# A change to a kernel

A Trainium2 kernel in Tile. Each change is traced through the code before it is run; then its result is given, and at the end why.

## The inputs

From the reference program:

~~~python
D_MODEL = 1024
BATCH = 1
SEQ = 512
DEPTH = 1
N_MEM = 256
EPS = 1e-6
GLA_HEADS = 4
GLA_DK = D_MODEL // 16
GLA_DV = D_MODEL // 8
GLA_RANK = 16
GLA_GATE_NORMALIZER = 16.0
GLA_CHUNK = 64
MOBA_HEADS = 4
MOBA_DH = D_MODEL // 16
MOBA_BLOCK = 256
MOBA_TOPK = 3
MOBA_QBLOCK = 128
MEM_HEADS = 4
MEM_DH = D_MODEL // 16
GLA_QK_W = GLA_HEADS * GLA_DK
GLA_V_W = GLA_HEADS * GLA_DV
MOBA_W = MOBA_HEADS * MOBA_DH
MEM_W = MEM_HEADS * MEM_DH
D_MIX = GLA_V_W + MOBA_W + MEM_W
IN_SPLITS = (GLA_QK_W, GLA_QK_W, GLA_V_W, GLA_V_W, GLA_RANK, MOBA_W, MOBA_W, MOBA_W, MEM_W)
D_IN = sum(IN_SPLITS)
N_GROUPS = 4
EXPERTS_PER_GROUP = 8
N_EXPERTS = N_GROUPS * EXPERTS_PER_GROUP
MOE_TOPK = 2
MOE_FF = D_MODEL // 2
MOE_BLOCK = 128
LRU_WIDTH = D_MODEL
LRU_BLOCKS = 16
LRU_BLOCK_W = LRU_WIDTH // LRU_BLOCKS
LRU_C = 8.0
CONV_W = 4
ATT_HEADS = 16
ATT_HEAD_DIM = 64
ATT_WIDTH = ATT_HEADS * ATT_HEAD_DIM
Q_BLOCK = 128
D_FF = 4 * D_MODEL
PLE_DIM = 256
NORM_EPS = 1e-6
def setup_inputs(seed=0):
    out = dict(first_inputs(seed))
    for name, value in second_inputs(seed + 1).items():
        if name != "x":
            out[name + "_2"] = value
    return out
def setup_inputs(seed=0):
    import zlib
    import numpy as np
    out = dict(_drawn_inputs(seed))
    spreads = {}
    factors = {'mem_norm_g': 8.0,
     'gla_out_norm_g': 9.52,
     'moba_q_norm_g': 8.0,
     'moba_k_norm_g': 8.0,
     'mem_q_norm_g': 8.0,
     'mem_k_norm_g': 8.0,
     'b_router_group': 25.015,
     'b_router_expert': 4.367,
     'norm_mix_g_2': 5.909,
     'b_rgate_2': 25.37,
     'b_igate_2': 21.732,
     'norm_mlp_g_2': 12.289,
     'norm_ple_g_2': 200.0,
     'norm_final_g_2': 22.829,
     'ffn_norm_g': 3.431,
     'conv_b_2': 3.933,
     'w_ple_gate_2': 21.968,
     'p_2': 8.0,
     'w_ple_2': 8.0}
    for name, (base, spread) in spreads.items():
        noise = np.random.default_rng([zlib.crc32(name.encode()), seed]).standard_normal(out[name].shape)
        drawn = base * np.exp(spread * noise) if base else spread * noise
        out[name] = jnp.asarray(drawn.astype(out[name].dtype))
    for name, factor in factors.items():
        out[name] = (out[name] * factor).astype(out[name].dtype)
    return out
~~~

## The kernel

This version passes the check below. Parts that the changes do not touch are left out, as marked.

~~~python
from contextlib import ExitStack
from itertools import chain
import concourse.bass as bass
import concourse.tile as tile
from concourse import mybir
from concourse.masks import make_identity
F32 = mybir.dt.float32
F32R = mybir.dt.float32r
BF16 = mybir.dt.bfloat16
U32 = mybir.dt.uint32
I32 = mybir.dt.int32
AF = mybir.ActivationFunctionType
ALU = mybir.AluOpType
AX = mybir.AxisListType
PSUM = bass.MemoryType.PSUM
P = 128
S = 512
D = 1024
NT = S // P
KD = D // P
# ... lines 21 to 24 left out
SLOTS = 64
FF = 512
# ... lines 27 to 32 left out
def _program(tc, nc, es, I, out):
    cp = es.enter_context(tc.tile_pool(name="cp", bufs=1))
    wp = es.enter_context(tc.tile_pool(name="wp", bufs=2))
    ap_ = es.enter_context(tc.tile_pool(name="ap_", bufs=20))
    cnt = [0]
    def nm(s):
        cnt[0] += 1
        return f"{s}_{cnt[0]}"
# ... lines 41 to 48 left out
    def a4(shape, dt=F32):
        return ap_.tile(shape, dt, tag="a", name=nm("a"))
    def bank(t, shape):
        return banks[t][0].tile(list(shape), F32, tag=t, name=nm(t))
    def mm(shape=(P, 512)):
        return bank("mm", shape)
    def sc(shape=(P, 512)):
        return bank("sc", shape)
    def pvb(shape=(P, 512)):
        return bank("pv", shape)
    def tr(shape=(P, 4, P)):
        return bank("tr" if "tr" in banks else "pv", shape)
    def b32(ap):
        return ap.bitcast(F32)
    psum(mm=3, sc=2, tr=2, pv=1)
# ... lines 64 to 71 left out
    def load_gains(names, r0):
# ... lines 73 to 75 left out
        for name, n in names:
            src = I[name][0]
            if n == 1:
                for j in range(2):
                    nc.sync.dma_start(raw[r:r + 1, 64 * j:64 * j + 64], src.unsqueeze(0))
# ... lines 81 to 83 left out
            if name == "conv_w_2":
                src = src.rearrange("k (c p) -> (k c) p", p=P)
            else:
                src = src.rearrange("(c p) -> c p", p=P)
            nc.sync.dma_start(raw[r:r + n, :], src)
# ... lines 89 to 102 left out
    def rstd_of(pool, ss, dim, eps=EPS):
        n = ss.shape[1]
# ... lines 105 to 109 left out
    def split(hi, lo, src, scale=1.0):
        i = nc.scalar.activation(hi, src, AF.Identity, scale=scale)
        if isinstance(scale, float) and scale == 1.0:
            nc.vector.tensor_tensor(lo, src, b32(hi), op=ALU.subtract)
        else:
            nc.vector.scalar_tensor_tensor(lo, src, scale, b32(hi), op0=ALU.mult, op1=ALU.subtract)
        return i
# ... lines 117 to 123 left out
    def mmul(ps, lhs, rhs, start, stop, more=False):
        i = nc.tensor.matmul(ps, lhs, rhs, start=start, stop=stop, skip_group_check=more).ins
        key = ps.tensor.name
        if start and key in last_of:
            tc.add_manual_dep(i, last_of[key], no_sync, reason="bank order")
        if stop:
            last_of[key] = i.name
        chained(i)
# ... lines 132 to 148 left out
    def mm3(ps, lh, ll, rh, rl, first, last, more=False):
        mmul(ps, lh, rh, first, False, more)
        mmul(ps, lh, rl, False, False, more)
        mmul(ps, ll, rh, False, last, more)
    def load_w(src):
        parts = src if isinstance(src, list) else [src]
        kk = parts[0].shape[0] // P
        n = sum(s_.shape[1] for s_ in parts)
        w = wp.tile([P, kk, n], F32, tag="w", name=nm("w"))
        n0 = 0
        for s_ in parts:
            n1 = n0 + s_.shape[1]
# ... lines 161 to 163 left out
    class Halves:
        def __init__(self, shape):
            self.t = [a4([P, 4, shape[2]], F32R) for _ in range(2)]
# ... lines 167 to 169 left out
    class Stream:
        def __init__(self, pool, srcs, n_half=0):
            self.pool, self.srcs, self.i, self.n_half = pool, srcs, 0, n_half
            self.raw, self.hl, self.todo, self.pool_too, self.own = [], [], [], (), {}
# ... lines 174 to 176 left out
        def ahead(self, n, parts=1):
            self.tick(99)
            while len(self.hl) <= min(n, len(self.srcs) - 1):
                self.load(len(self.hl))
                w = self.raw[len(self.hl)]
                if len(self.hl) < self.n_half:
                    wh, wl = Halves(w.shape), Halves(w.shape)
                elif len(self.hl) in self.own:
                    wh, wl = self.own[len(self.hl)]
                else:
                    wh = self.pool.tile(list(w.shape), F32R, tag="wh", name=nm("wh"))
                    wl = self.pool.tile(list(w.shape), F32R, tag="wl", name=nm("wl"))
# ... lines 189 to 194 left out
                n_k = w.shape[1] // parts
# ... lines 196 to 213 left out
    def evac(dst, src, scale=None):
        ev[0] += 1
        if ev[0] % 2:
            if scale is None:
                nc.vector.tensor_copy(dst, src)
            else:
                nc.vector.tensor_scalar(dst, src, scale, None, op0=ALU.mult)
        else:
            if scale is None:
                nc.scalar.activation(dst, src, AF.Copy)
            else:
                nc.scalar.activation(dst, src, AF.Identity, scale=scale)
    V = nc.vector
    hpool_cm = tc.tile_pool(name="hp1", bufs=2, side="right")
# ... lines 228 to 233 left out
    def t8(shape, dt=F32):
        return t1.tile(list(shape), dt, tag="t8", name=nm("t8"), bufs=6)
    def t2(shape, dt=F32):
        return t1.tile(list(shape), dt, tag="t2", name=nm("t2"), bufs=8)
# ... lines 238 to 240 left out
    def load_rows(src, n, c0=0):
        ts = []
        for c in range(c0, n):
            t = a4([P, D])
            nc.sync.dma_start(t, src[c * P:(c + 1) * P, :])
# ... lines 246 to 252 left out
    st = Stream(hp, [w_in[:, c:c + 256] for c in (0, 256, 512, 768, 1552, 1808, 2064, 1024, 1280, 2320)]
                + [w_kv[:, 0:256], w_kv[:, 256:512]]
                + [w_out[:, c:c + 256] for c in range(0, D, 256)] + [I["w_ple_2"][0]])
# ... lines 256 to 277 left out
    eight = [mm() for _ in range(3)] + [sc() for _ in range(2)] + [tr((P, S)) for _ in range(2)] + [pvb()]
    hT = [a4([P, 2, S], F32R) for _ in range(KD)]
    WK = 2
    ss0 = t1.tile([P, NT], F32, name="ss0")
    for c in range(NT):
# ... lines 283 to 287 left out
        if c % 2:
            cs = slice((c - 1) * P, (c + 1) * P)
            for k in range(KD):
                q0 = k % 2 * 256
                i_ = split(hT[k][:, 0, cs], hT[k][:, 1, cs], eight[c // 2 * 4 + k // 2][:, q0:q0 + 256],
                           scale=gc("attn_norm_g", k))
                if (c, k) == (1, WK):
                    lr_after = i_
        if c == 1:
            i_ = split(w_lrh, w_lrl, w_lr)
# ... lines 298 to 300 left out
    junk0 = t8([P, D])
# ... lines 302 to 305 left out
    rt0 = rstd_of(t1, ss0, D)
    rsq0 = t1.tile([P, NT], F32, name="rsq0")
    V.tensor_tensor(rsq0, rt0, rt0, op=ALU.mult)
# ... lines 309 to 341 left out
    def run(steps):
        for _ in steps:
            pass
    def fm1(consume):
        wh, wl = st.get(4)
        for m in range(2):
            ps = mm()
            for k in range(KD):
                mm3(ps, wh[:, k, m * P:(m + 1) * P], wl[:, k, m * P:(m + 1) * P],
                    hT[k][:, 0, :], hT[k][:, 1, :], k == 0, k == KD - 1)
# ... lines 352 to 355 left out
    def tm1(nch, consume, cc_hl):
        wh, wl = st.get(4)
        for c2 in range(nch // 2):
            ps = mm((P, 2, 256))
# ... lines 360 to 368 left out
    def h_hl(k, c):
        return hT[k][:, 0, c * P:(c + 1) * P], hT[k][:, 1, c * P:(c + 1) * P]
    lr_ps = mm()
    def lr(k):
        mm3(lr_ps[0:16, :], w_lrh[:, k, :], w_lrl[:, k, :], hT[k][:, 0, :], hT[k][:, 1, :], k == 0, k == KD - 1)
    expT, kinT, kenT = (a4([P, 2, S]) for _ in range(3))
# ... lines 375 to 383 left out
    def decay(m):
        gps_ = sc()
        mmul(gps_, w_gk[:, m * P:(m + 1) * P], lrT, start=True, stop=True)
# ... lines 387 to 389 left out
        act(ab, ab, AF.Exp, scale=-1.0)
        act(ab, ab, AF.Ln, bias=1.0)
        V.tensor_scalar(g16, gps_, bcol, 0.0, op0=ALU.add, op1=ALU.min)
        V.tensor_tensor(g16, g16, ab, op=ALU.subtract)
# ... lines 394 to 396 left out
        act(ec, cuf, AF.Exp, scale=1.0 / 16.0)
        act(g16, cuf, AF.Exp, scale=-1.0 / 16.0)
# ... lines 399 to 401 left out
        act(ke, ke, AF.Exp, scale=1.0 / 16.0)
# ... lines 403 to 409 left out
    for i, _ in enumerate(chain(fm1(lambda m, ps: q_ps.append(ps)), fm1(got_k))):
        if LR + i < KD:
            lr(LR + i)
        if i == RB[0]:
            rp = sc()
            mmul(rp, ones, dg.rearrange("p c t -> p (c t)"), True, True)
# ... lines 416 to 427 left out
    V.tensor_tensor(w_r, w_r, gffn.broadcast_to([P, KD, 36]), op=ALU.mult)
    w_rh = rp_.tile([P, KD, 36], F32R, name="w_rh")
    w_rl = rp_.tile([P, KD, 36], F32R, name="w_rl")
    split(w_rh, w_rl, w_r)
    iota64 = rp_.tile([P, SLOTS], F32, name="iota64")
    nc.gpsimd.iota(iota64, pattern=[[1, SLOTS]], base=1, channel_multiplier=0,
# ... lines 434 to 443 left out
    nc.gpsimd.iota(thr, pattern=[[SLOTS, 8]], base=SLOTS, channel_multiplier=0, allow_small_or_imprecise_dtypes=True)
# ... lines 445 to 447 left out
    mbq, mbk, mbv = (a4([P, NT, 256]) for _ in range(3))
# ... lines 449 to 451 left out
    def scaled(dst, ps, rtok, c2):
        for ci in range(2):
            c = 2 * c2 + ci
            evac(dst[:, c, :], ps[:, ci, :], scale=rtok[:, c:c + 1])
    def heads_normed(dst, ps, rtok, rsq, c2):
# ... lines 457 to 461 left out
        V.tensor_reduce(ss, sq, axis=AX.X, op=ALU.add)
# ... lines 463 to 468 left out
        def scale():
            V.tensor_tensor(d8, p8, rr.unsqueeze(2).broadcast_to([P, 8, 64]), op=ALU.mult)
        soon(6, scale)
# ... lines 472 to 476 left out
    def to_qz(qz, raw, pr, i):
# ... lines 478 to 480 left out
        for j in range(2):
            sl = slice(64 * j, 64 * j + 64)
            evac(qz[sl, pr, j, :], pt.rearrange("p c t -> p (c t)")[sl, :], scale=gqk[sl, i:i + 1])
# ... lines 484 to 488 left out
    memT, tiles = [], {"mbv": mbv}
# ... lines 490 to 492 left out
    def projections():
# ... lines 494 to 510 left out
        def mem_rows(k2):
# ... lines 512 to 516 left out
            for k in range(2):
                split(memT[k2][:, k, 0, :], memT[k2][:, k, 1, :], pt[:, k, :], scale=gc("mem_norm_g", 2 * k2 + k))
# ... lines 519 to 527 left out
        rtm = rstd_of(t1, ssm, D)
        rsqm = t1.tile([P, 2], F32, name="rsqm")
        V.tensor_tensor(rsqm, rtm, rtm, op=ALU.mult)
# ... lines 531 to 584 left out
    for n in range(7):
        c, par = n // 2, n % 2
        for m in range(2):
            ps = tr((P, P))
            for j in range(2):
                h = 2 * m + j
                mmul(ps[64 * j:64 * j + 64, :], kez[:, c, par, h * 64:(h + 1) * 64],
# ... lines 592 to 597 left out
    for c in range(NT):
        sl = slice(c * P, (c + 1) * P)
        pa = tr()
        for h in range(4):
            mmul(pa[:, h, :], kinT[:, h // 2, sl], qd[h // 2][:, h % 2, sl], start=True, stop=True)
        at = at_bufs[c % 2]
# ... lines 604 to 606 left out
        for h in range(4):
            mmul(po[:, h, :], at[:, h, :], gv[:, c, h * P:(h + 1) * P], start=True, stop=False)
            for par in range(2):
                n = 2 * c + par
                mmul(po[64 * par:64 * par + 64, h, :],
# ... lines 612 to 627 left out
    def weigh(u):
        (nk_of, scores, _, _, _), h, c = units[u]
        n = nk_of(c)
        src, sign = scores(h, c)
        mn = t1.tile([P, 1], F32, tag="mn", name=nm("mn"), bufs=4)
        if sign < 0:
            V.tensor_reduce(mn, src, axis=AX.X, op=ALU.min)
        else:
            V.tensor_reduce(mn, src, axis=AX.X, op=ALU.max)
# ... lines 637 to 639 left out
        act(p, src, AF.Exp, bias=mn, scale=float(sign), accum_out=rs)
        ri = t1.tile([P, 1], F32, tag="ri", name=nm("ri"), bufs=4)
        V.reciprocal(ri, rs)
        V.tensor_scalar(p, p, ri, None, op0=ALU.mult)
        ps_[u] = p
    def turn(u):
        (nk_of, _, _, kchunks, _), h, c = units[u]
# ... lines 647 to 653 left out
    def values(u):
        (nk_of, _, vname, kchunks, dst_k0), h, _ = units[u]
# ... lines 656 to 659 left out
        for b in range(kchunks):
            q0 = b * P if nk_of(0) == P else 0
            mmul(pv[0][64 * j:64 * j + 64, q0:], vtile[:, b, h * 64:(h + 1) * 64], PTs[u][:, b, q0:],
                 start=(b == 0), stop=(b == kchunks - 1))
        if j:
            m = a4([P, 2, S], F32R)
            split(m[:, 0, :], m[:, 1, :], pv[0])
            mixT[dst_k0 + h // 2] = m
    mqz, mkT = tiles["mqz"], tiles["mkT"]
    def moba_scores(h, c):
        n = (c + 1) * P
        ps = sc()
        mmul(ps[:, :n], mqz[:, h // 2, h % 2, c * P:(c + 1) * P], mkT[:, h // 2, :n], start=True, stop=True)
# ... lines 673 to 686 left out
    def wo_early():
        yield from proj
        for h in range(4):
# ... lines 690 to 693 left out
            split(m[:, 0, :], m[:, 1, :], pt.rearrange("p c t -> p (c t)"))
            mixT[h] = m
            yield 0.43
        for g, c2 in BEFORE:
            if c2 == 0:
                parts[g] = st.get(4)
            parts[g, c2] = mm((P, 2, 256))
            for ci in range(2):
                for _ in wo_part(parts[g, c2], *parts[g], 2 * c2 + ci, K1):
# ... lines 703 to 707 left out
    def mem_scores(h, c):
        cqz, ckT = tiles["cqz"], tiles["ckT"]
        ps = sc()
        mmul(ps[:, :N_MEM], cqz[:, h // 2, h % 2, c * P:(c + 1) * P], ckT[:, h // 2, :], start=True, stop=True)
# ... lines 712 to 735 left out
    wm_cm = tc.tile_pool(name="wm", bufs=7)
    wm = wm_cm.__enter__()
    pT = wm.tile([P, 2, 2, S], F32R, tag="wm", name="pT")
    st.own[len(st.srcs) - 1] = [wm.tile([P, 2, D], F32R, tag="wm", name=nm("wpl")) for _ in range(2)]
    rings = {"wm": wm, "w": wp, "wh": hp, "wl": hp}
    ring = ["wm"] * 4 + ["w"] * 2 + ["wh", "wl"] * 2 + ["wm"] * 3
    wi = [0]
    def wtile(shape):
        tag = ring[wi[0] % len(ring)]
        wi[0] += 1
        return rings[tag].tile(list(shape), F32, tag=tag, name=nm(tag))
    wg_d, wu_d, wd_d = I["w_gate"][0], I["w_up"][0], I["w_down"][0]
    def load_up(src, e, half):
        w = wtile([P, 4, FF])
        nc.sync.dma_start(w, src[e, half * 512:(half + 1) * 512, :].rearrange("(p k) f -> p k f", p=P))
        return w
    def load_down(e, half):
        w = wtile([P, 2, D])
        nc.sync.dma_start(w, wd_d[e].rearrange("(p k) f -> p k f", p=P)[:, 2 * half:2 * half + 2, :])
        return w
    def loads():
        gate, up_, down = (lambda e, h: load_up(wg_d, e, h)), (lambda e, h: load_up(wu_d, e, h)), load_down
        for e0 in range(0, N_EXPERTS, 4):
            for pr, fn in ((0, gate), (0, up_), (1, gate), (0, down), (1, up_), (1, down)):
                for half in range(2):
                    for e in range(2):
                        yield fn(e0 + 2 * pr + e, half)
    loads_ = loads()
    ahead = [next(loads_) for _ in range(4)]
    dr_cm = tc.tile_pool(name="dr", bufs=1, space=bass.MemoryType.DRAM)
    dr = dr_cm.__enter__()
    emb_d = dr.tile([P, NT, D], F32, name="emb_d")
# ... lines 768 to 772 left out
    def rms1():
        ss1t = tm.tile([P, NT], F32, name="ss1t", bufs=1)
        V.tensor_reduce(ss1t, ss1, axis=AX.X, op=ALU.add)
        norm.append(rstd_of(tm, ss1t, D))
    def got_o(g, c2, ps):
        xx = xt[g][:, 2 * c2:2 * c2 + 2, :]
        V.tensor_tensor(xx, xx, ps, op=ALU.add)
        def post():
# ... lines 781 to 793 left out
            xr[:] = [tm.tile([P, 2, 256], F32R, tag=t, name=nm("xr"), bufs=b) for t, b in (("ohT", 2), (("sg", "hT")[c2], 1))]
# ... lines 795 to 820 left out
    def turn_p():
        for k in range(2):
# ... lines 823 to 825 left out
            split(pT[:, k, 0, :], pT[:, k, 1, :], pt.rearrange("p c t -> p (c t)"))
    MARKS = {16: (5, 11), 4: (3,), (3, 0): (5, 11), (3, 1): (4, 7, 10)}
    for g, c2 in [(0, 0), (0, 1), (1, 1), (1, 0), (2, 0), (2, 1), (3, 0), (3, 1)]:
        if g not in parts:
            parts[g] = st.get(2 if g == 3 else 4)
        ps = parts.get((g, c2)) or mm((P, 2, 256))
# ... lines 832 to 835 left out
        n = sum(len(ks) for _, ks in todo)
        i = 0
        for c, ks in todo:
            for _ in wo_part(ps, *parts[g], c, ks):
# ... lines 840 to 848 left out
            pin = load_w(I["p_2"][0, 0])
    wh_p, wl_p = st.get()
    def embed():
        for c in range(NT):
            cs = slice(c * P, (c + 1) * P)
            e = a4([P, D])
            for h in range(2):
                hs = slice(512 * h, 512 * h + 512)
                pp = (mm, sc)[h]()
                for k in range(2):
                    mm3(pp, pT[:, k, 0, cs], pT[:, k, 1, cs], wh_p[:, k, hs], wl_p[:, k, hs], k == 0, k == 1)
                    if k == 0:
                        yield
                nc.scalar.activation(e[:, hs], pp, AF.Copy)
                if h:
                    nc.gpsimd.dma_start(emb_d[:, c, :], e)
                yield
    emb_ = embed()
    def embed_some(n):
        for _ in range(n):
            next(emb_, None)
    EM = (0, 2, 1, 99)
    embed_some(EM[0])
    for f in posts:
        f()
        embed_some(EM[1])
    r1, = norm
    ltT = tm.tile([36, S], F32, tag="ohT", name="ltT", bufs=2)
    lp = tr()
    V.tensor_copy(ltT, lt_ps[0:36, :])
    for c in range(NT):
        tpose(lp[:, c, 0:36], ltT[:, c * P:(c + 1) * P], ident[0:36, 0:36])
    embed_some(EM[2])
    def rt(shape, dt=F32):
        n = nm("rt")
        return tm.tile([P] + list(shape), dt, tag=n, name=n, bufs=1)
    L = rt([4, 36])
    V.tensor_tensor(L, lp[:, :, 0:36], r1.unsqueeze(2).broadcast_to([P, 4, 36]), op=ALU.mult)
    V.tensor_tensor(L, L, b_r.unsqueeze(1).broadcast_to([P, 4, 36]), op=ALU.add)
    def first_max(v, n):
        m = rt([4])
        V.tensor_reduce(m, v, axis=AX.X, op=ALU.max)
        t = rt([4, n])
        V.tensor_tensor(t, v, m.unsqueeze(2).broadcast_to([P, 4, n]), op=ALU.is_equal)
        V.tensor_tensor(t, t, rev8[:, 0:n].unsqueeze(1).broadcast_to([P, 4, n]), op=ALU.mult)
        f = rt([4])
        V.tensor_reduce(f, t, axis=AX.X, op=ALU.max)
        V.tensor_tensor(t, t, f.unsqueeze(2).broadcast_to([P, 4, n]), op=ALU.is_equal)
        return m, t
    lg = L[:, :, 0:4]
    gm, ohg = first_max(lg, 4)
    ohg4 = ohg.unsqueeze(3).broadcast_to([P, 4, 4, 8])
    lem = rt([4, 4, 8])
    V.tensor_tensor(lem, L[:, :, 4:36].rearrange("p c (g e) -> p c g e", e=8), ohg4, op=ALU.mult)
    le = rt([4, 8])
    V.tensor_reduce(le, lem.rearrange("p c g e -> p c e g"), axis=AX.X, op=ALU.add)
    m1, oh1 = first_max(le, 8)
    le2 = rt([4, 8])
    V.scalar_tensor_tensor(le2, oh1, NEG, le, op0=ALU.mult, op1=ALU.add)
    m2, oh2 = first_max(le2, 8)
    sel = rt([4, 8])
    V.tensor_tensor(sel, oh1, oh2, op=ALU.add)
    Mb = rt([4, 32], BF16)
    V.tensor_tensor(Mb.rearrange("p c (g e) -> p c g e", e=8), sel.unsqueeze(2).broadcast_to([P, 4, 4, 8]), ohg4, op=ALU.mult)
    embed_some(EM[3])
    rk = tr((P, 4, 32))
    Mb2 = Mb.rearrange("p c e -> p (c e)")
    rk2 = rk.rearrange("p c e -> p (c e)")
    mmul(rk2, tri_b, Mb2, True, False)
    for s_ in range(1, 4):
        mmul(rk2[:, 32 * s_:], ones_b, Mb2[:, :128 - 32 * s_], False, s_ == 3)
    cn = tr((P, 32))
    for c in range(NT):
        mmul(cn, ones_b, Mb[:, c, :], c == 0, c == NT - 1)
    embed_some(99)
    pe_chain.clear()
    rsel = rt([4, 32])
    for e_ in (slice(0, 4), slice(4, 32)):
        V.scalar_tensor_tensor(rsel[:, :, e_], rk[:, :, e_], 1.0, Mb[:, :, e_], op0=ALU.add, op1=ALU.mult)
# ... lines 928 to 939 stand in the diff
                        mmul(ps[:, kk, :], xl[half, c // 2][:, c % 2, k0 + kk, :], oh[:, c, :], False, c == NT - 1)
                k = half * 4 + k0
                V.tensor_tensor(X[:, k0:k0 + per, :], ps,
                                gffn4[:, k:k + per].unsqueeze(2).broadcast_to([P, per, nsl]), op=ALU.mult)
            XT.append(X)
            yield
    class Experts:
        def __init__(self, XT, s0, ne, wg, wu, wd, oh_pair, g_of):
            self.XT, self.s0, self.ne, self.n = XT, s0, ne, ne * SLOTS
            self.wg, self.wu, self.wd, self.oh, self.g_of = wg, wu, wd, oh_pair, g_of
            self.rows = []
        def _up(self, ps, w, ks):
            for k in ks:
                for e in range(self.ne):
                    s0 = self.s0 + 64 * e
                    mmul(ps[64 * e:64 * e + 64, :], self.XT[k // 4][:, k % 4, s0:s0 + 64], w()[e][k // 4][:, k % 4, :],
                         k == 0, k == KD - 1)
        def gate(self, ks=range(KD)):
            if ks[0] == 0:
                self.gps = mm()
            self._up(self.gps, self.wg, ks)
        def prepare(self):
            n, ne = self.n, self.ne
            self.ohT = tm.tile([P, S], F32R, tag="ohT", name=nm("ohT"), bufs=2)
            tp = tr()
            for c in range(NT):
                tpose(tp[0:n, c, :], b32(self.oh[:, c, :]))
            nc.scalar.activation(self.ohT[0:n], tp[0:n].rearrange("p c t -> p (c t)"), AF.Copy)
            self.wsl = tm.tile([P, 2], F32, tag="wsl", name=nm("wsl"), bufs=3)
            wps = tr((P, 8))
            for c in range(NT):
                mmul(wps[0:n, 0:2 * ne + 2], self.oh[:, c, :], self.g_of(c), c == 0, c == NT - 1)
            V.tensor_reduce(self.wsl[0:n, 1:2], wps[0:n, 2 * ne:2 * ne + 2], axis=AX.X, op=ALU.add)
            for e in range(ne):
                sl = slice(64 * e, 64 * e + 64)
                V.tensor_reduce(self.wsl[sl, 0:1], wps[sl, 2 * e:2 * e + 2], axis=AX.X, op=ALU.add)
        def up(self):
            self.ups = mm()
            self._up(self.ups, self.wu, range(KD))
        def hidden(self):
            n, rsl = self.n, self.wsl[0:self.n, 1:2]
            self.sg = tm.tile([P, FF], F32, tag="sg", name=nm("sg"), bufs=1)
            by_chunk = lambda t: t[0:n].rearrange("p (j k) -> p k j", k=4)
            sg = self.sg[0:n].rearrange("p (k j) -> p k j", k=4)
            act(sg, by_chunk(self.gps), AF.Silu, scale=rsl)
            V.scalar_tensor_tensor(sg, by_chunk(self.ups), rsl, sg, op0=ALU.mult, op1=ALU.mult)
        def turn(self):
            n = self.n
            tp = tr()
            for f in range(4):
                tpose(tp[:, f, 0:n], self.sg[0:n, f * P:(f + 1) * P], ident[0:n, 0:n])
            self.hT = tm.tile([P, 4, P], F32, tag="hT", name=nm("hT"), bufs=1)
# ... lines 992 to 1009 stand in the diff
                        mmul(ps, x.rows[m // 4][0:x.n, t, ms], x.ohT[0:x.n], i + t == 0, i == len(xs) - 1 and t == 1)
                xx = x1T[m // 2][:, m % 2, :]
                V.tensor_tensor(xx, xx, ps, op=ALU.add)
                if after:
                    after(m)
            return f
        return [add(m) for m in range(KD)]
    it = rt([1])
    V.memset(it, 0.0)
    def overflow():
        pick, t32 = rt([32]), rt([32])
        V.tensor_tensor(pick, incl, it.broadcast_to([P, 32]), op=ALU.is_gt)
        V.tensor_tensor(t32, excl, it.broadcast_to([P, 32]), op=ALU.is_le)
        V.tensor_tensor(pick, pick, t32, op=ALU.mult)
        V.tensor_tensor(t32, e_iota, pick, op=ALU.mult)
        ef, ei = rt([1]), rt([1], I32)
        V.tensor_reduce(ef, t32, axis=AX.X, op=ALU.add)
        V.tensor_copy(ei, ef)
        V.tensor_tensor(t32, excl, pick, op=ALU.mult)
        b0 = rt([1])
        V.tensor_reduce(b0, t32, axis=AX.X, op=ALU.add)
        V.tensor_tensor(b0, it, b0, op=ALU.subtract)
        V.tensor_scalar(b0, b0, float(SLOTS), float(SLOTS), op0=ALU.mult, op1=ALU.add)
        t4 = rt([4, 32])
        pk = pick.unsqueeze(1).broadcast_to([P, 4, 32])
        rc, gcl = rt([4]), rt([4])
        V.tensor_tensor(t4, rsel, pk, op=ALU.mult)
        V.tensor_reduce(rc, t4, axis=AX.X, op=ALU.add)
        V.tensor_tensor(rc, rc, b0.broadcast_to([P, 4]), op=ALU.subtract)
        V.tensor_tensor(t4, G, pk, op=ALU.mult)
        V.tensor_reduce(gcl, t4, axis=AX.X, op=ALU.add)
        g2 = rt([4, 4], F32R)
        for i, t in ((0, gcl), (2, r1)):
            V.tensor_copy(g2[:, :, i], t)
            V.tensor_tensor(g2[:, :, i + 1], t, b32(g2[:, :, i]), op=ALU.subtract)
        oh = a4([P, NT, SLOTS], F32R)
# ... lines 1046 to 1070 stand in the diff
        x.prepare()
        x.up()
# ... lines 1073 to 1079 stand in the diff
    def l8():
        n = nm("l8")
        return tm.tile([P, 8], F32, tag=n, name=n, bufs=1)
    la_abs, sps, s2, pol = l8(), l8(), l8(), l8()
    coef = cp.tile([P, 8], F32, name="coef")
    nc.scalar.activation(la_abs, lam, AF.Abs)
    act(la_abs, la_abs, AF.Exp, scale=-1.0)
    V.tensor_scalar(s2, la_abs, 2.0, None, op0=ALU.add)
    V.reciprocal(s2, s2)
    V.tensor_tensor(sps, la_abs, s2, op=ALU.mult)
    V.tensor_tensor(s2, sps, sps, op=ALU.mult)
    V.memset(pol, 1.0 / 17.0)
    for n in (15, 13, 11, 9, 7, 5, 3, 1):
        V.tensor_tensor(pol, pol, s2, op=ALU.mult)
        V.tensor_scalar(pol, pol, 1.0 / n, None, op0=ALU.add)
    V.tensor_tensor(pol, pol, sps, op=ALU.mult)
    V.tensor_scalar(coef, lam, -1.0, 0.0, op0=ALU.mult, op1=ALU.max)
    V.scalar_tensor_tensor(coef, pol, 2.0, coef, op0=ALU.mult, op1=ALU.add)
    V.tensor_scalar(coef, coef, 8.0, None, op0=ALU.mult)
    hp2_cm = tc.tile_pool(name="hp2", bufs=2, side="right")
    w2 = I["w_in_2"][0]
    ORDER = [("qk", 0), ("v", 0), ("qk", 1), ("v", 1), ("qk", 2), ("qk", 3), ("qk", 4), ("v", 2), ("qk", 5), ("qk", 6),
             ("v", 3), ("qk", 7)]
    GATES = (((), (0,)), ((), (1,)), ((), ()), ((2,), (3,)))
    def plan2():
        def cols(src, n0):
            return src[:, n0:n0 + 256]
        p = []
        for b in range(4):
            for i in range(2):
                p.append(cols(w2, i * D + 256 * b))
                p += [cols(w2, 5 * D + 256 * m) for m in GATES[b][i]]
        p += [cols(I["w_br_lru_2"][0], 256 * g) for g in range(4)]
        for t, n in ORDER:
            if t == "v":
                p.append(cols(w2, 4 * D + 256 * n))
            else:
                p.append([w2[:, q * D + P * n:q * D + P * n + P] for q in (2, 3)])
        p += [cols(w2, 6 * D + 256 * g) for g in range(4)]
        p += [cols(I["w_br_att_2"][0], 256 * g) for g in range(4)]
        p += [cols(I["w_out_2"][0], 256 * g) for g in range(4)]
        up, down = I["w_mlp_up_2"][0], I["w_mlp_down_2"][0]
        ups = [[cols(up, q * D + 256 * g) for g in range(4)] for q in range(4)]
        downs = [[cols(down[q * D:(q + 1) * D, :], 256 * g) for g in range(4)] for q in range(4)]
        p += ups[0]
        for q in range(1, 4):
            p += ups[q] + downs[q - 1]
        p += downs[3]
        p += [cols(I["w_ple_gate_2"][0], 256 * g) for g in range(4)]
        return p
    st = Stream(None, plan2(), n_half=1)
    xT = x1T
    def xch(m):
        return xT[m // 2][:, m % 2, :]
    def scale_row(gname, m, new=a4):
        h = new([P, 2, S], F32R)
        split(h[:, 0, :], h[:, 1, :], xch(m), scale=gc(gname, m))
        return h
    xg, adds, sq2 = [], [], []
    def square_row(m):
        if m == 0:
            sq2[:] = [a4([P, 2, S]), a4([P, 2, S])]
        t = sq2[0][:, 0, :] if m == 0 else (sq2[0][:, 1, :], sq2[1][:, 0, :], sq2[1][:, 1, :])[m % 3]
        nc.scalar.activation(t, xch(m), AF.Square)
        if m:
            nc.gpsimd.tensor_tensor(sq2[0][:, 0, :], sq2[0][:, 0, :], t, op=ALU.add)
    def squares_to(m):
        if m:
            square_row(m - 1)
        if m == KD - 1:
            square_row(m)
    def row_done(m):
        xg.append(scale_row("norm_mix_g_2", m))
        squares_to(m)
    def one_hot(q):
        oh = a4([P, NT, 4, SLOTS], F32R)
        for c in [slice(i, i + 1) for i in range(NT)] if q == 0 else [slice(0, NT)]:
            sh = [P, c.stop - c.start, 4, SLOTS]
            made = V.tensor_tensor(oh[:, c], rsel[:, c, 4 * q:4 * q + 4].unsqueeze(3).broadcast_to(sh),
                            iota64.unsqueeze(1).unsqueeze(1).broadcast_to(sh), op=ALU.is_equal)
        return oh, made
    oh, made = one_hot(0)
# ... lines 1162 to 1164 left out
    behind(V.tensor_tensor(eg, lg, gm.unsqueeze(2).broadcast_to([P, 4, 4]), op=ALU.subtract))
    act(eg, eg, AF.Exp)
    pg = rt([4])
    V.tensor_reduce(pg, eg, axis=AX.X, op=ALU.add)
    ed = rt([4])
    behind(V.tensor_tensor(ed, m2, m1, op=ALU.subtract))
    act(ed, ed, AF.Exp)
    wa, wb = rt([4]), rt([4])
    V.scalar_tensor_tensor(wa, ed, 1.0, pg, op0=ALU.add, op1=ALU.mult)
    V.reciprocal(wa, wa)
    V.tensor_tensor(wb, wa, ed, op=ALU.mult)
    gw, gw2 = rt([4, 8]), rt([4, 8])
    V.tensor_tensor(gw, oh1, wa.unsqueeze(2).broadcast_to([P, 4, 8]), op=ALU.mult)
    V.tensor_tensor(gw2, oh2, wb.unsqueeze(2).broadcast_to([P, 4, 8]), op=ALU.mult)
    V.tensor_tensor(gw, gw, gw2, op=ALU.add)
    G = rt([4, 32])
    V.tensor_tensor(G.rearrange("p c (g e) -> p c g e", e=8), gw.unsqueeze(2).broadcast_to([P, 4, 4, 8]), ohg4, op=ALU.mult)
    Ghl = rt([4, 16, 6], F32R)
    G2 = G.rearrange("p c (n e) -> p c n e", e=2)
    rb16 = r1.unsqueeze(2).broadcast_to([P, 4, 16])
    V.tensor_copy(Ghl[:, :, :, 0:4:2], G2)
    V.tensor_tensor(Ghl[:, :, :, 1:4:2], G2, b32(Ghl[:, :, :, 0:4:2]), op=ALU.subtract)
    behind(V.tensor_copy(Ghl[:, :, :, 4], rb16))
    V.tensor_tensor(Ghl[:, :, :, 5], rb16, b32(Ghl[:, :, :, 4]), op=ALU.subtract)
    ov = tm.tile([P, 32, 8], F32, tag="junk", name="ov", bufs=1)
    behind(V.tensor_tensor(ov, cnt_e.unsqueeze(2).broadcast_to([P, 32, 8]), thr.unsqueeze(1).broadcast_to([P, 32, 8]), op=ALU.is_gt))
    ex = rt([32])
    V.tensor_reduce(ex, ov, axis=AX.X, op=ALU.add)
    incl = rt([32])
    V.tensor_tensor_scan(incl, ones[:, 0:32], ex, 0.0, op0=ALU.mult, op1=ALU.add)
    excl = rt([32])
    V.tensor_tensor(excl, incl, ex, op=ALU.subtract)
    n_ex = rt([1], I32)
    V.tensor_copy(n_ex, incl[:, 31:32])
    N_PAIRS = N_EXPERTS // 2
    groups = {}
    def weights(g):
        while len(groups) <= min(g + 2, 3 * N_PAIRS - 1):
            while len(ahead) < 4:
                ahead.append(next(loads_))
            groups[len(groups)] = [[ahead[e], ahead[2 + e]] for e in range(2)]
            del ahead[:4]
        return groups[g]
    def pair(p, XT, oh):
        g0, j = 6 * (p // 2), p % 2
        wg, wu, wd = [lambda g=g0 + i: weights(g) for i in ((0, 1, 3), (2, 4, 5))[j]]
        ohf = oh.rearrange("p c e s -> p c (e s)")
        sl = slice(2 * j * SLOTS, (2 * j + 2) * SLOTS)
        return Experts(XT, sl.start, 2, wg, wu, wd, ohf[:, :, sl], lambda c: Ghl[:, c, p, :])
    pe_chain.append(None)
    XT = []
    x = pair(0, XT, oh)
    for i, _ in enumerate(dispatch(oh.rearrange("p c e s -> p c (e s)"), 4 * SLOTS, XT)):
        x.gate(range(4 * i, 4 * i + 4))
    x.prepare()
    for p in range(N_PAIRS):
        last = p == N_PAIRS - 1
        if p % 2 == 0:
            nxt = pair(p + 1, XT, oh)
            fill = [lambda: nxt.gate(range(4)), lambda: nxt.gate(range(4, KD))]
        elif not last:
            oh, _ = one_hot(p // 2 + 1)
            XT = []
            nxt = pair(p + 1, XT, oh)
            rows_ = dispatch(oh.rearrange("p c e s -> p c (e s)"), 4 * SLOTS, XT)
            fill = [lambda: next(rows_), lambda: next(rows_)]
        else:
            rest = sums([before])
            fill = [lambda: [f() for f in rest[:4]], lambda: [f() for f in rest[4:]]]
        x.up()
        x.hidden()
        fill[0]()
        x.turn()
        fill[1]()
        if last:
            st.ahead(0)
            st.load(1)
        x.down()
        if not last:
            if p % 2:
                nxt.gate()
                for f in sums([before, x]):
                    f()
                if p == N_PAIRS - 3:
                    pe_chain.clear()
# ... lines 1250 to 1256 stand in the diff
    adds = sums([x], row_done)
    pe_chain.clear()
    for f in adds:
        f()
    hpool_cm.__exit__(None, None, None)
    wm_cm.__exit__(None, None, None)
    hp2 = hp2_cm.__enter__()
    st.pool = hp2
    tm_cm.__exit__(None, None, None)
    rp_cm.__exit__(None, None, None)
    psum(mm=4, sc=2, pv=2)
    a2_cm = tc.tile_pool(name="a2", bufs=4)
    a2p = a2_cm.__enter__()
    sm_cm = tc.tile_pool(name="sm", bufs=1)
    sm = sm_cm.__enter__()
    def rms_cols():
        ps = tr((P, NT))
        for c in range(NT):
            mmul(ps[:, c:c + 1], sq2[0][:, 0, c * P:(c + 1) * P], ones[:, 0:1], True, True)
        sst = sm.tile([P, NT], F32, tag="sst", name=nm("sst"), bufs=1)
        V.tensor_copy(sst, ps)
        rt_ = rstd_of(sm, sst, D)
        dg = sq2[0][:, 1, :]
        V.tensor_tensor(dg.rearrange("p (c t) -> p c t", t=P), ident.unsqueeze(1).broadcast_to([P, NT, P]),
                        rt_.unsqueeze(2).broadcast_to([P, NT, P]), op=ALU.mult)
        return rt_, dg
    def rms_row(dg):
        rp = tr((P, S))
        mmul(rp, ones, dg, True, True)
        rb = sm.tile([P, S], F32, tag="rb", name=nm("rb"), bufs=1)
        V.tensor_copy(rb, rp)
        return rb
    def rms_between(steps):
        for i, _ in enumerate(steps):
            if i == 3:
                rt_, dg = rms_cols()
            if i == 11:
                rb = rms_row(dg)
        return rt_, rb
    late = []
    def later(n, fn):
        late.append([n, fn])
    def tick_late():
        for e in late:
            e[0] -= 1
        due = [e for e in late if e[0] == 0]
        late[:] = [e for e in late if e[0] > 0]
        for e in due:
            e[1]()
    def fm_both(rows, new=mm):
        wh, wl = st.get(2)
        st.tick(2)
        pss = [new(), new()]
        for k in range(KD):
            for m in range(2):
                mm3(pss[m], wh[:, k, m * P:(m + 1) * P], wl[:, k, m * P:(m + 1) * P],
                    rows[k][:, 0, :], rows[k][:, 1, :], k == 0, k == KD - 1)
        return pss
    def tm_steps(nch, consume, cc_hl, fine=False):
        wh, wl = st.get(4 if fine else 1)
        for c2 in range(nch // 2):
            ps = mm((P, 2, 256))
            for ci in range(2):
                for k in range(KD):
                    h, l = cc_hl(k, 2 * c2 + ci)
                    mm3(ps[:, ci, :], h, l, wh[:, k, :], wl[:, k, :], k == 0, k == KD - 1)
                    if fine and k % 4 == 3:
                        st.tick()
                    if fine and (ci, k) != (1, KD - 1):
                        yield 0.5
            consume(c2, ps)
            yield 0.5
    def fm_pair(*a):
        for _ in fm_steps(*a):
            pass
    def fm_steps(rows, consume, fine=False):
        wh, wl = st.get(4 if fine else 1)
        for m in range(2):
            ps = mm()
# ... lines 1336 to 1348 left out
    for i, n in enumerate(("w_rgate_2", "w_igate_2")):
        src = I[n][0].rearrange("(m j) c d -> j c m d", j=2)
        for j in range(2):
            nc.sync.dma_start(bd[64 * j:64 * j + 64, :, i, :], src[j])
# ... lines 1353 to 1362 left out
    eg_t = [a2p.tile([P, 2, S], F32, tag="a2", name=nm("eg")) for _ in range(4)]
# ... lines 1364 to 1369 left out
    def lru(b):
# ... lines 1371 to 1401 left out
        def rest():
            act(th, la, AF.Tanh)
            act(la, la, AF.Exp, scale=-1.0)
# ... lines 1405 to 1421 left out
        def rest3():
            for i in range(2):
# ... lines 1424 to 1426 left out
                split(y[:, 0, :], y[:, 1, :], th[:, i, :])
# ... lines 1428 to 1458 left out
    psum(mm=2, sc=3, tr=2, pv=1)
    tp_cm = tc.tile_pool(name="at", bufs=1)
    at = tp_cm.__enter__()
# ... lines 1462 to 1478 left out
    yatt = [a4([P, 2, S]) for _ in range(4)]
    HALF = [slice(0, 64), slice(64, 128)]
    kts, vts = {}, {}
    def got_qk(hp_):
        def f(i, ps):
            qf = at.tile([P, S], F32, tag="qf", name=nm("qf"), bufs=1)
            if i == 0:
                assert hp_ < 2 or 8 * (hp_ - 1) - 1 in sps_
                V.scalar_tensor_tensor(qf, ps, 0.125, rb, op0=ALU.mult, op1=ALU.mult)
                for e in range(2):
                    qq, ql = qqs[hp_ % 2][e], qls[hp_ % 2][e]
                    own, oth = HALF[e], HALF[1 - e]
                    nc.scalar.activation(qq[own, :], qf[own, :], AF.Copy)
                    nc.sync.dma_start(b32(qq[oth, :]), b32(qq[own, :]))
                    nc.gpsimd.tensor_tensor(ql[own, :], qf[own, :], b32(qq[own, :]), op=ALU.subtract)
            else:
                V.tensor_tensor(qf, ps, rb, op=ALU.mult)
                kts[hp_] = []
                for e in range(2):
                    kt = at.tile([P, S], F32R, tag="kt", name=nm("kt"), bufs=4)
                    own, oth = HALF[e], HALF[1 - e]
                    nc.scalar.activation(kt[own, :], qf[own, :], AF.Copy)
                    nc.gpsimd.tensor_tensor(kt[oth, :], qf[own, :], b32(kt[own, :]), op=ALU.subtract)
                    kts[hp_].append(kt)
        return f
    def got_v2(g):
        vts[2 * g], vts[2 * g + 1] = a4([P, NT, 4, 64], F32R), a4([P, NT, 4, 64], F32R)
        def f(c2, ps):
            for ci in range(2):
                c = 2 * c2 + ci
                for j in range(2):
                    v = vts[2 * g + j][:, c, :, :]
                    src = ps[:, ci, j * P:(j + 1) * P].rearrange("p (e d) -> p e d", d=64)
                    split(v[:, 0::3, :], v[:, 1:3, :], src, scale=rtok[:, c:c + 1])
# ... lines 1513 to 1516 left out
    live, sps_, pvs = {}, {}, {}
    def scores(u):
# ... lines 1519 to 1521 left out
        ps = sc()
        kt = kts[hp_][e][:, 0:max(n, 256)]
        mmul(ps[:, 0:max(n, 256)], qqs[hp_ % 2][e][:, cs], kt, True, False)
        mmul(ps[:, 0:max(n, 256)], qls[hp_ % 2][e][:, cs], kt, False, False)
        mmul(ps[:, cs], ident_b, negm, False, True)
# ... lines 1527 to 1529 left out
        act(ab, ab, AF.Exp, scale=-1.0)
        act(ab, ab, AF.Ln, bias=1.0)
        V.scalar_tensor_tensor(ab, z, 0.0, ab, op0=ALU.max, op1=ALU.add)
        su = at.tile([P, S], F32, tag="su", name=nm("su"), bufs=2)[:, 0:n]
        V.tensor_tensor_scan(su[:, ::-1], ab[:, ::-1], ab[:, ::-1], 0.0, op0=ALU.add, op1=ALU.max)
        V.tensor_tensor(su, z, su, op=ALU.subtract)
# ... lines 1536 to 1553 left out
        live[u] = ah
    def values(u):
# ... lines 1556 to 1562 left out
        for t in range(2):
            mmul(pv[:, q0:], v, live[u][:, t, :n], kc == 3 and t == 0, kc == 0 and t == 1, True)
        if kc == 0:
            own, oth = HALF[e], HALF[1 - e]
            y = yatt[hp_ // 2][own, hp_ % 2, :]
            nc.scalar.activation(y, pv[oth, :], AF.Copy)
            V.tensor_tensor(y, pv[own, :], y, op=ALU.add)
# ... lines 1570 to 1587 left out
    for _ in fm_steps(xg, got_qk(0)):
        pass
    for _ in tm_steps(NT, got_v2(0), xg_hl):
# ... lines 1591 to 1594 left out
    for _ in fm_steps(xg, got_qk(1), fine=True):
# ... lines 1596 to 1626 left out
    psum(mm=6, pv=2)
    xp_cm = tc.tile_pool(name="xp", bufs=8)
    xp = xp_cm.__enter__()
    def x4(shape, dt):
        return xp.tile(shape, dt, tag="xp", name=nm("xp"))
# ... lines 1632 to 1639 left out
    for m in range(KD):
        y = x4([P, 2, S], F32R)
        split(y[:, 0, :], y[:, 1, :], yatt[m // 2][:, m % 2, :])
        yah.append(y)
    merged = []
    def got_br2(m0):
        def f(j, ps):
# ... lines 1647 to 1650 left out
            split(y[:, 0, :], y[:, 1, :], t)
# ... lines 1652 to 1669 left out
    gfin = fp.tile([P, D], F32, name="gfin")
# ... lines 1671 to 1673 left out
    def mlp_up(q):
        nonlocal rb
        hid = []
        def got(j, ps):
# ... lines 1678 to 1681 left out
            split(h[:, 0, :], h[:, 1, :], t)
            hid.append(h)
        for g in range(4):
            if q == 0 and g == 0:
                pss = fm_both(xg)
                _, rb = rms_between(fm_steps(xg, lambda j, ps: pss.append(ps), fine=True))
                for i in range(4):
                    got(i, pss[i])
            elif q or g > 1:
                fm_pair(xg, got)
# ... lines 1692 to 1701 left out
    emb = [a4([P, D]) for _ in range(NT)]
# ... lines 1703 to 1707 left out
    for g in range(4):
        gs = slice(g * 256, (g + 1) * 256)
        wh, wl = st.get()
        gps_ = []
        for ks in (range(5), range(5, KD)) if g == 0 else (range(KD),):
            for c in range(NT):
                cs = slice(c * P, (c + 1) * P)
                if ks[0] == 0:
                    gps_.append(mm((P, 256)))
# ... lines 1717 to 1722 left out
        if g == 0:
            rtok, _ = rms_cols()
            for c in range(NT):
                t = a4([P, D])
# ... lines 1727 to 1732 left out
            def finish(g, c, gp):
                gs = slice(g * 256, (g + 1) * 256)
                s_ = fp.tile([P, 256], F32, tag="s_", name=nm("s_"), bufs=3)
                act(s_, gp, AF.Sigmoid, scale=rtok[:, c:c + 1])
# ... lines 1737 to 1742 left out
                if g == 2:
                    V.tensor_reduce(s3[:, c:c + 1], ss[:, c, 0:3], axis=AX.X, op=ALU.add)
                    V.tensor_scalar(s3[:, c:c + 1], s3[:, c:c + 1], 1.0 / D, EPS, op0=ALU.mult, op1=ALU.add)
            def last(c):
                xx = x_[c]
                rr = rstd_of(fp, ss[:, c, 3:4], D, s3[:, c:c + 1])
# ... lines 1749 to 1754 left out
                else:
                    nc.scalar.activation(xx[:, 0:512], xx[:, 0:512], AF.Copy, scale=rr)
# ... lines 1757 to 1776 left out
def kernel(**inputs):
# ... lines 1778 to 1782 left out
    for name in _INS:
        a = _np.ascontiguousarray(inputs[name])
        arrays[f"in_{name}_dram"] = a
        aps[name] = nc.dram_tensor(f"in_{name}_dram", a.shape, mybir.dt.from_np(a.dtype), kind="ExternalInput").ap()
    out = nc.dram_tensor("out_0_dram", (1, S, D), F32, kind="ExternalOutput").ap()
# ... lines 1788 to 1791 left out
~~~

## The check

Each version is built for the chip and then run in the instruction-level simulator with its race detector on. The run must end, and the outputs must be finite and agree with the reference within bounds. A version can fail by a data race, a semaphore race, a deadlock, NaN or inf, wrong values, a read of memory that it has not written, or a refusal by the build. The simulator fills memory that was never written with NaN and refuses most reads of bytes that still belong to an earlier tile. Tile gives a tile its slot at its first write; tiles of one tag take their slots in the order in which the code first writes them, while other ready work may be reordered; a deadlock over slots is found when the kernel is built. The race detector takes semaphore waits and drains, with what follows from them, as order. Queue order serves between TensorE's matmuls and transposes, except in the row-tile case below; on another engine it does not order a compute instruction's write after an earlier compute instruction's read, whatever the distance. It also counts as data races, when nothing orders them, two engines on one PSUM bank and 32-partition quadrant, reads included; two matmuls from different row tiles of one tiling mode into one bank and quadrant; and two Pool instructions in which different Q7 cores both read or both write the same 16 partitions, the cores being counted from each operand's start partition. A wait on an engine's compute instruction covers its earlier compute instructions. Most reads of SBUF or PSUM bytes last written under another tensor's name are refused, padding included.

## Change 1, to the kernel above

~~~diff
--- before.py
+++ after.py
@@ -928,12 +928,14 @@
     cnt_e = rt([32])
     V.tensor_copy(cnt_e, cn)
     psum(mm=4, tr=2, yp=2)
-    def dispatch(oh, nsl, XT):
+    def yp(shape=(P, 512)):
+        return bank("yp", shape)
+    def dispatch(oh, nsl, XT, new=mm):
         per = 512 // nsl if nsl >= 128 else 4
         for half in range(2):
             X = a4([P, 4, nsl])
             for k0 in range(0, 4, per):
-                ps = mm((P, per, nsl))
+                ps = new((P, per, nsl))
                 for kk in range(per):
                     for c in range(NT):
                         mmul(ps[:, kk, :], xh[half, c // 2][:, c % 2, k0 + kk, :], oh[:, c, :], c == 0, False)
@@ -992,18 +994,18 @@
             nc.scalar.activation(self.hT[:, :, 0:n], tp[:, :, 0:n], AF.Copy)
         def down(self):
             for hf in range(2):
-                yp = bank("yp", (P, 512))
+                ps = yp()
                 for f in range(4):
                     for e in range(self.ne):
-                        mmul(yp[64 * e:64 * e + 64, :], self.hT[:, f, 64 * e:64 * e + 64],
+                        mmul(ps[64 * e:64 * e + 64, :], self.hT[:, f, 64 * e:64 * e + 64],
                              self.wd()[e][f // 2][:, f % 2, hf * 512:(hf + 1) * 512], f == 0, f == 3)
                 y = a4([P, 2, S], F32R)
-                split(y[0:self.n, 0, :], y[0:self.n, 1, :], yp[0:self.n], scale=self.wsl[0:self.n, 0:1])
+                split(y[0:self.n, 0, :], y[0:self.n, 1, :], ps[0:self.n], scale=self.wsl[0:self.n, 0:1])
                 self.rows.append(y)
-    def sums(xs, after=None):
+    def sums(xs, after=None, new=mm):
         def add(m):
             def f():
-                ps = mm()
+                ps = new()
                 ms = slice((m % 4) * P, (m % 4 + 1) * P)
                 for i, x in enumerate(xs):
                     for t in range(2):
@@ -1046,25 +1048,25 @@
         V.tensor_tensor(oh, rc.unsqueeze(2).broadcast_to([P, NT, SLOTS]),
                         iota64.unsqueeze(1).broadcast_to([P, NT, SLOTS]), op=ALU.is_equal)
         e_reg = nc.sync.value_load(ei[0:1, 0:1], min_val=0, max_val=N_EXPERTS - 1)
-        def dyn(src, half):
-            w = wm.tile([P, 4, FF] if src.shape[1] == D else [P, 2, D], F32, tag="wm", name=nm("wm"))
-            src = src[bass.ds(e_reg, 1), :, :]
-            if w.shape[1] == 4:
-                src = src[:, 512 * half:512 * half + 512, :].rearrange("e (p k) f -> p (e k) f", p=P)
-            else:
-                src = src.rearrange("e (p k) f -> p (e k) f", p=P)[:, 2 * half:2 * half + 2, :]
-            nc.sync.dma_start(w, src)
-            return w
+        own = [wm.tile([P, 2048], F32, tag="wm", name=nm("wm")) for _ in range(2)]
         class Blocks:
             def __init__(self, src):
                 self.src, self.got = src, {}
             def __getitem__(self, half):
                 if half not in self.got:
-                    self.got[half] = dyn(self.src, half)
+                    src = self.src[bass.ds(e_reg, 1), :, :]
+                    k = self.src.shape[1] // 256
+                    w = own[half].rearrange("p (k f) -> p k f", k=k)
+                    if k == 4:
+                        src = src[:, 512 * half:512 * half + 512, :].rearrange("e (p k) f -> p (e k) f", p=P)
+                    else:
+                        src = src.rearrange("e (p k) f -> p (e k) f", p=P)[:, 2 * half:2 * half + 2, :]
+                    nc.sync.dma_start(w, src)
+                    self.got[half] = w
                 return self.got[half]
         wg, wu, wd = [[Blocks(src)] for src in (wg_d, wu_d, wd_d)]
         XT = []
-        for _ in dispatch(oh, SLOTS, XT):
+        for _ in dispatch(oh, SLOTS, XT, yp):
             pass
         x = Experts(XT, 0, 1, lambda: wg, lambda: wu, lambda: wd, oh, lambda c: g2[:, c, :])
         x.gate()
@@ -1073,7 +1075,7 @@
         x.hidden()
         x.turn()
         x.down()
-        for f in sums([x]):
+        for f in sums([x], new=yp):
             f()
         V.tensor_scalar(it, it, 1.0, None, op0=ALU.add)
     lam = gcols[:, col["lru_lambda_2"]:col["lru_lambda_2"] + 8]
@@ -1250,7 +1252,7 @@
                     n_extra = nc.values_load(n_ex[0:1, 0:1], min_val=0, max_val=16)
                     with tc.If(n_extra > 0):
                         with tc.For_i(0, n_extra, 1):
-                            V.tensor_scalar(it, it, 1.0, None, op0=ALU.add)
+                            overflow()
                     pe_chain.append(None)
             nxt.prepare()
             before, x = x, nxt
~~~

### Trace

1. The diff, hunk by hunk.
- Hunk 1: adds `yp()` over PSUM tag "yp" (2 banks); `dispatch` gets `new=mm`.
- Hunk 2: `down` renames its local to `ps = yp()`; `sums` gets `new=mm`.
- Hunk 3: `dyn` (one "wm" tile per block) is replaced by two tiles `own`, [P, 2048] F32, tag "wm" (bufs 7), shared by gate, up and down; the overflow `dispatch` uses `yp`.
- Hunk 4: the overflow `sums` uses `yp`.
- Hunk 5: the body of `For_i` inside `If` becomes `overflow()`. All of `overflow` is newly traced code.

2. Hunks 1 and 2 on the main path. The defaults keep `mm`, and `yp()` equals `bank("yp", (P, 512))`. `down` no longer binds `yp` locally, so the outer function is found. The main path is unchanged.

3. State at the call. `p == N_PAIRS - 3` is p = 13. The loop runs after `x.down()`, `nxt.gate()` and `sums([before, x])`, and before `nxt.prepare()`. The block is scheduled as a unit, so a tile written before it and read after it holds its slot throughout. Live then, among others: `nxt.gps` of pair 14 (one "mm" bank), `XT` (two "a" tiles), `oh` of q = 7, and prefetched weights.

4. PSUM slots. Question: does the body need more banks than are free?
- "mm": 4 banks, `nxt.gps` holds one. The body takes `gps` and `ups`, both live to `hidden`: 3 of 4.
- "yp": `per = 4`, one tile (P, 4, 64) per half, 1 KiB, freed by the `tensor_tensor` into `X`. Then two tiles in `down`, freed by `split`, then eight in `sums`, each freed by its add. Two banks rotate without a cycle.
- "tr": `tp`, `wps`, then `tp` of `turn`; each is evacuated inside the body.
- Groups kk = 0..3 share one bank and run one after another on TensorE. Each `start` clears bits only, and no earlier group is resumed, so finished columns keep their data.

5. "wm" slots. Question: are two slots free when `own` is first written? `ring` has 13 entries; positions 0-3 and 10-12 are "wm". Group g holds loads 4g..4g+3.
- Pair 13 uses groups (38, 40, 41), pair 14 (42, 43, 45), pair 15 (44, 46, 47).
- `weights(41)` in `x.down()` creates groups up to 43. `nxt.gate()` calls `weights(42)`, creating up to 44, loads 0..179.
- Group 42 is consumed by `nxt.gate()`. Groups 43 and 44, loads 172..179, are read after the loop. Since 169 = 13·13, their positions are 3..10.
- Position 3 and position 10 are "wm"; 4, 5 are "w"; 6..9 are "wh"/"wl". So 2 of 7 "wm" slots are held.
- `pT` and the two "wpl" tiles were consumed by `embed_some(99)`.
Five slots are free against two needed, and 2048 × 4 B = 8 KiB equals [P, 4, 512] F32.

6. Reuse of `own`. `k = shape[1] // 256`: gate and up have 1024 rows, k = 4, view [P, 4, 512]; down has 512 rows, k = 2, view [P, 2, 1024]. Both match the `src` rearranges.
- `x.gate()`: k = 0 loads gate half 0 into `own[0]`, k = 0..3 read it; k = 4 loads `own[1]`.
- `x.up()`: a different `Blocks`, so its own `got`; k = 0 overwrites `own[0]`, after all gate matmuls in program order.
- `x.down()`: hf = 0, f = 0 loads `own[0]`, f = 2 loads `own[1]`; hf = 1 reuses `got`, and nothing overwrote them between.
Each overwrite follows the last read of the old contents in the trace, on the same tile, so Tile's write-after-read wait orders the DMA behind the matmuls. Across trips the back edge drains.

7. SBUF tags in "tm". Question: is a bufs-limited tag held across the loop?
- "ohT" (2): `before.ohT` and `x.ohT` are last read by `sums([before, x])` before the block; `nxt.ohT` comes afterwards.
- "wsl" (3): the last reader is `split` in `x.down()`.
- "sg", "hT" (1): pair 13's are consumed by `turn` and `down`.
- `xh`, `xl` are read by the overflow `dispatch`. The last main dispatch is also at p = 13, so their life extends only from there through the loop. Their allocation lines are left out, as is the full count of live "a" tiles; the body adds at most five to a tag of 20.
- New `rt` tiles: two of 128 B, `t4` 512 B, `g2` 64 B and several tiny ones, about 1.3 KiB per partition. The pool total cannot be formed.

8. Item selection. `thr` = 64, 128, …, 512; `ex` counts thresholds below `cnt_e`. Suppose expert 5 has 150 tokens and no other overflows: ex = 2, excl[5] = 0, incl[5] = 2, n_extra = 2.
- Trip 0: pick = (incl > 0)·(excl ≤ 0) selects 5 only, since later experts have excl = 2. b0 = 0·64 + 64 = 64.
- `rsel` is rank + 1, so `rc` = 1..64 for ranks 65..128, matching `iota64` base 1.
- Trip 1, the last: b0 = 128, ranks 129..150.
- Unrouted tokens give rc = −b0, no match. A count of exactly 64 gives ex = 0, correctly.
- 1024 assignments bound the sum of `ex` by 16, the `max_val`.
`it` is incremented once, at the end of `overflow`.

9. Reads of written memory with n = 64.
- `prepare`: `tp[0:64]` written and read; `wps[0:64, 0:4]` from `g2[:, c, :]`, whose four columns are written for i = 0, 2. Columns 2:4 give r1, columns 0:2 the gate weight.
- `wsl`, `sg`, `ohT` and `rows` are written and read on `[0:n]`; `hT[:, :, 0:64]` is read at `0:64`.
- Empty slots have zero `X` and zero scale, so Silu(0) = 0; no NaN arises.
- `G`, `incl`, `excl`, `rsel` are written before the pair loop. The line writing `e_iota` is left out.

10. Legality and order.
- Each VectorE instruction has one PSUM input; two SBUF inputs start at partition 0.
- `e_reg` is loaded on `nc.sync`, and the dynamic DMAs issue there, F32 to F32 without cast.
- `oh` and `g2` are produced as F32R for the matmuls that read them.
- The matmuls with 64 contraction rows in `sums` all start at partition 0, one row tile.
- The adds into `x1T` are read-modify-writes on tracked tiles and precede `row_done`.
- `last_of` keys are tile names, new in the body; `pe_chain.clear()` precedes the block. The body of `chained` is left out.

11. Weighing. No step reaches a fault: slots suffice in "mm", "yp", "tr" and "wm", the selection arithmetic covers each overflowing token once, and partial tiles are read only where written. The riskiest new access is `nc.sync.dma_start(w, src)` overwriting `own[half]` for up and down; it is closed by the lazy `if half not in self.got` load, which places it after the previous matrix's matmuls on the same tile. Unclosed are the SBUF total and the left-out lines. The forecast is a pass.

Verdict before the run: it passes the check (chance of passing: 66 in 100).

### Result

The version passed the check. It also gave the right result on a Trainium2 chip.

## Why change 1 passed

A near version deadlocked:

~~~text
DeadlockException: Deadlock detected!
Tile wm_1059_6020 (needed by I-5897, BassTileConditionalBlock from kernel.py::1253) is waiting for a slot of tag 'wm' of pool 'wm' (bufs=7); only 2 of that tag's slots are held (by wm_1024_5779, wm_1035_5817), but this control-flow block can't start until as many are free as its body uses.
Tile w_1098_6172 (needed by I-6173, InstDMACopy from kernel.py::750) is waiting for a slot of tag 'w' of pool 'wp' (bufs=2); all of that tag's slots are held by w_1025_5781, w_1026_5783.
[cut]
~~~

From that version to this one:

~~~diff
--- before.py
+++ after.py
@@ -1049,13 +1049,5 @@
                         iota64.unsqueeze(1).broadcast_to([P, NT, SLOTS]), op=ALU.is_equal)
         e_reg = nc.sync.value_load(ei[0:1, 0:1], min_val=0, max_val=N_EXPERTS - 1)
-        def dyn(src, half):
-            w = wm.tile([P, 4, FF] if src.shape[1] == D else [P, 2, D], F32, tag="wm", name=nm("wm"))
-            src = src[bass.ds(e_reg, 1), :, :]
-            if w.shape[1] == 4:
-                src = src[:, 512 * half:512 * half + 512, :].rearrange("e (p k) f -> p (e k) f", p=P)
-            else:
-                src = src.rearrange("e (p k) f -> p (e k) f", p=P)[:, 2 * half:2 * half + 2, :]
-            nc.sync.dma_start(w, src)
-            return w
+        own = [wm.tile([P, 2048], F32, tag="wm", name=nm("wm")) for _ in range(2)]
         class Blocks:
             def __init__(self, src):
@@ -1063,5 +1055,13 @@
             def __getitem__(self, half):
                 if half not in self.got:
-                    self.got[half] = dyn(self.src, half)
+                    src = self.src[bass.ds(e_reg, 1), :, :]
+                    k = self.src.shape[1] // 256
+                    w = own[half].rearrange("p (k f) -> p k f", k=k)
+                    if k == 4:
+                        src = src[:, 512 * half:512 * half + 512, :].rearrange("e (p k) f -> p (e k) f", p=P)
+                    else:
+                        src = src.rearrange("e (p k) f -> p (e k) f", p=P)[:, 2 * half:2 * half + 2, :]
+                    nc.sync.dma_start(w, src)
+                    self.got[half] = w
                 return self.got[half]
         wg, wu, wd = [[Blocks(src)] for src in (wg_d, wu_d, wd_d)]
~~~

The tight place is tag "wm" at the `tc.If` block. The rule comes from the message, not from a skill page: the block cannot start until as many slots of a tag are free as its body uses.

At p = 13, groups 43 and 44 (loads 172..179, ring positions 3..10) are prefetched and read only after the block. Positions 3 and 10 are "wm", matching the two holders `wm_1024_5779` and `wm_1035_5817`, so 5 of 7 slots are free.

In the near version `dyn` calls `wm.tile` once per block: two halves each of gate, up and down, 6 tiles against 5 free. The holders are released only after the block, so nothing moves. The wait of `w_1098_6172` is likely a consequence. The earlier passing kernel also had `dyn`, but never called `overflow`.

`own = [wm.tile([P, 2048], F32, tag="wm", ...) for _ in range(2)]` cuts the need to 2. The load under `if half not in self.got` is traced after the matmuls on the previous contents, so Tile orders each overwrite.

The earlier kernel passed with a loop that only incremented `it`, so `n_extra` is likely 0 for these inputs. Neither the simulator nor the chip run shows that the body executed.

The trace in hindsight. Step 5 decided it: 2 "wm" slots held, as the message confirms, 5 free, 2 needed. Step 11 ranked the overwrite of `own[half]` above this count.

Step 7 is false in "about 1.3 KiB": the new `rt` tiles total 876 B, 992 B padded to 32 B.

Step 8 is off by one in "ranks 65..128" and "ranks 129..150": those are values of `rsel`, and by its own "rank + 1" the ranks are 64..127 and 128..149. Step 10's "has one PSUM input" should read at most one, since most of the body's VectorE instructions have none.

Step 4 argued from rotation, not the entry rule; "yp" (12 tiles, 2 banks) likely holds because none is held across the block.

Steps 7 to 10 rested on left-out lines (`xh`, `xl`, `tri_b`, `e_iota`, `chained`). The build settles SBUF space and slot counts. The values in steps 6, 8 and 9 stay unconfirmed, as no run shows `n_extra` above 0.

To carry over. When code is moved into a `tc.If` or `tc.For_i` block, count per tag the tiles that the body uses, those written before the block included, capped at `bufs` ("yp" passed with 12 tiles on 2 banks), and compare them with `bufs` minus the tiles written before the block and read after it that the body does not use. Prefetched weights count among those holders.
